# A change to a kernel

A Trainium2 kernel in raw Bass. Each change is traced through the code before it is run; then its result is given, and at the end why.

## The inputs

From the reference program:

~~~python
D_MODEL = 1024
BATCH = 1
SEQ = 512
DEPTH = 2
HEAD_DIM = 64
ROPE_THETA = 10000.0
EPS = 1e-6
N_MIXERS = 2
DIL_GROUPS = ((128, 1), (512, 4), (2048, 16))
N_DIL_GROUPS = len(DIL_GROUPS)
DIL_HEADS = D_MODEL // HEAD_DIM
DIL_WIDTH = DIL_HEADS * HEAD_DIM
DIL_IN = 3 * N_DIL_GROUPS * DIL_WIDTH + DIL_WIDTH
DIFF_HEADS = D_MODEL // HEAD_DIM // 2
DIFF_QK_DIM = HEAD_DIM
DIFF_V_DIM = 2 * HEAD_DIM
DIFF_WIDTH = DIFF_HEADS * DIFF_V_DIM
DIFF_QK_WIDTH = 2 * DIFF_HEADS * DIFF_QK_DIM
DIFF_IN = 2 * DIFF_QK_WIDTH + 2 * DIFF_WIDTH
Q_BLOCK = 128
N_DIL_LAYERS = (DEPTH + 1) // 2
N_DIFF_LAYERS = DEPTH // 2
DEPTH_2 = 1
CHUNK = 64
A_HEADS = 8
A_HEAD_DIM = 64
A_WIDTH = A_HEADS * A_HEAD_DIM
IDX_HEADS = 4
IDX_DIM = 64
TOPK_MAX = 256
REL_BUCKETS = 32
REL_MAX_DIST = 128
SSM_GROUPS = 16
SSM_GROUP_CH = 16
SSM_WIDTH = SSM_GROUPS * SSM_GROUP_CH
SSM_STATE = 64
DT_MIN = 0.001
DT_MAX = 0.1
MEM_TOKENS = 256
MEM_HEADS = 4
MEM_HEAD_DIM = 64
N_BRANCHES = 3
FFN_DIM = 2816
def setup_inputs(seed=0):
    out = dict(first_inputs(seed))
    for name, value in second_inputs(seed + 1).items():
        if name != "x":
            out[name + "_2"] = value
    return out
def setup_inputs(seed=0):
    import zlib
    import numpy as np
    out = dict(_drawn_inputs(seed))
    spreads = {}
    factors = {'diff_lambda_q2': 5.868,
     'diff_lambda_k2': 8.0,
     'ffn1_norm_2': 8.0,
     'mix_norm_2': 8.0,
     'a_q_gain_2': 8.0,
     'a_k_gain_2': 8.0,
     'rel_bias_2': 3.227,
     'ssm_lambda_re_2': 64.0,
     'ssm_lambda_im_2': 44.008,
     'ssm_log_dt_2': 48.264,
     'ssm_b_re_2': 62.32,
     'ssm_b_im_2': 62.656,
     'ssm_c_re_2': 63.424,
     'ssm_c_im_2': 62.68,
     'mem_norm_2': 8.0,
     'm_q_gain_2': 8.0,
     'm_k_gain_2': 8.0,
     'ffn2_norm_2': 22.655,
     'final_norm_2': 7.751,
     'diff_lambda_q1': 6.932,
     'diff_lambda_k1': 8.0}
    for name, (base, spread) in spreads.items():
        noise = np.random.default_rng([zlib.crc32(name.encode()), seed]).standard_normal(out[name].shape)
        drawn = base * np.exp(spread * noise) if base else spread * noise
        out[name] = __import__('jax').numpy.asarray(drawn.astype(out[name].dtype))
    for name, factor in factors.items():
        out[name] = (out[name] * factor).astype(out[name].dtype)
    return out
~~~

## The kernel

This version passes the check below. Parts that the changes do not touch are left out, as marked.

~~~python
import math
from collections import Counter, namedtuple
from contextlib import ExitStack
import numpy as np
import concourse.bass as bass
from concourse import mybir
P = 128
D = 1024
S = 512
NT = S // P
KC = D // P
KP = 2
# ... lines 13 to 15 left out
HD = 64
# ... lines 17 to 25 left out
MEM = 256
W_IN = 4548
TOPK = min(256, S // 4)
BUCKETS = 32
# ... lines 30 to 33 left out
AX = mybir.AxisListType
# ... lines 35 to 51 left out
for _name, _n in (("pre0", D), ("post0", D), ("pre1", D), ("post1", D), ("ffn1", D), ("memory", D), ("mix", D), ("ffn2", D),
                  ("final", D), ("subln", P), ("lq1", HD), ("lk1", HD), ("lq2", HD), ("lk2", HD)):
# ... lines 54 to 58 left out
CH = 8
NCH = S // CH
GC = 16
# ... lines 62 to 68 stand in the diff
Piece = namedtuple("Piece", "w k0 kq c0 n parted split step halves landed")
class Plan:
    def __init__(self):
        self.jobs, self.panels, self.steps, self.pieces = [], [], [], []
        self.count = Counter()
        self.bank = [0] * 8
        self.use_of = {}
# ... lines 76 to 81 left out
    def job(self, kind, *at, banks=()):
        n = self.count[kind]
        self.count[kind] += 1
        use = tuple(self.fill(b) for b in banks)
        self.use_of[kind, n] = use
        self.jobs.append(Job(kind, at, n, use))
        return use
# ... lines 89 to 94 left out
    def panel(self, kind, w, c0, cols, form, at=(), K=KC, src="x", k_first=0, halves=1, after=()):
        parted = src in ("x", "hidden")
        pi, n = len(self.panels), self.count["panel", kind]
        self.count["panel", kind] += 1
        use = tuple(self.fill(b) for b in range(4))
        if src != "x":
            needs = (after,) * 4
        elif form == "feature":
            needs = (tuple(v for part in self.parts for v in part),) * 4
        else:
            needs = self.parts
        self.panels.append(Panel(kind, at, n, w, cols, K, form, src, use, needs))
        for first in range(0, K, 2 * KP):
            s, last = len(self.steps), first + 2 * KP >= K
            pieces = [self.piece(w, k_first + k, min(KP, K - k), c0, cols, parted, halves) for k in (first, first + KP) if k < K]
            if last:
                end = ("filled3", use[3])
            else:
                self.n_step += 1
                end = ("stepped", self.n_step)
# ... lines 115 to 121 stand in the diff
        self.parts = self.parts[:n] + (((f"drained{b + 1}", use[1]),),) + self.parts[n + 1:]
def interleave(main, side, ratio=1.0, finish=True):
    owed = 0.0
    for _ in main:
        owed += ratio
        while owed >= 1.0:
            owed -= 1.0
            next(side, None)
    if finish:
        for _ in side:
            pass
def chain(*streams):
    for stream in streams:
        yield from stream
# ... lines 136 to 147 stand in the diff
def norm_to_parts(plan, next_name, ready):
    for n in range(NT + 2):
        if n < NT:
# ... lines 151 to 177 left out
def dilated_layer(plan):
# ... lines 179 to 190 left out
        for m, _ in enumerate(plan.panel("vt", w, 6 * D + c, 512, "feature", at=(u,))):
# ... lines 192 to 209 left out
    side = iter(())
    for u in range(6):
        interleave(projections(u), side, UNIT_RATIO)
        side = attention(u)
# ... lines 214 to 220 left out
def differential_layer(plan):
# ... lines 222 to 228 left out
    def attention(u):
        jobs = [(hh, i) for hh in range(4) for i in range(NT)]
        N = len(jobs)
# ... lines 232 to 243 left out
    side = iter(())
    for u in range(2):
        interleave(projections(u), side, 1.5)
        side = attention(u)
# ... lines 248 to 257 left out
def feed_forward(plan, w_in, w_out, side=iter(())):
# ... lines 259 to 267 left out
    use = plan.panels[-1].use
    return lambda n: (f"drained{n}", use[n])
def before_hybrid(plan):
    plan.job("mem_in")
    for _ in range(6):
# ... lines 273 to 282 left out
        use = tuple(plan.fill(b) for b in (4, 5)) if first == 0 else use
# ... lines 284 to 308 left out
    for _ in range(TABLE_PARTS):
        plan.job("table_part")
        yield
    for f in range(2):
        plan.job("k_make", f, banks=(4, 5))
# ... lines 314 to 316 left out
    for _ in range(6):
        yield
    for f in range(4):
        plan.job("p_turn", f, banks=(4 + f % 2,))
        yield
def hybrid(plan):
# ... lines 323 to 419 stand in the diff
        for c in range(2):
            plan.job("fetch", 2 + c)
            yield from plan.panel("fold", "w_glu", D + c * 512, 512, "feature", at=(c,), K=2, src="y", after=(("gelu_made", 2),))
            yield from plan.panel("glu", "w_glu", c * 512, 512, "feature", at=(c,), K=2, src="y")
    def gates():
        for n, c in enumerate((4, 5, 2, 3, 0, 1)):
            if n == 5:
                plan.job("fetch", 0)
                plan.job("fetch", 1)
# ... lines 429 to 441 stand in the diff
        run_all(plan.panel("merge", "w_o_a", c * 512, 512, "feature", at=(0, c), K=4, src="qa", after=after))
    plan.parts = ((("merged_parts", 8),),) * 4
    for c in range(2):
        run_all(plan.panel("w_out", "w_out", c * 512, 512, "tile", at=(c,)))
    use = plan.panels[-1].use
    return lambda n: (f"drained{n}", use[n])
def make_plan():
    plan = Plan()
# ... lines 450 to 471 left out
    def up(self, k=1):
        self.n += k
        return k
def program(nc, I, out):
    ctx = ExitStack()
    with ctx:
        def sb(name, shape, dt=F32):
# ... lines 479 to 497 left out
        arena = sb("arena", [P, ARENA])
        bank = [ctx.enter_context(nc.psum_tensor(f"bank{i}", [P, 512], F32)) for i in range(8)]
# ... lines 500 to 505 left out
        plan = make_plan()
        jobs, panels, steps, pieces, use_of = plan.jobs, plan.panels, plan.steps, plan.pieces, plan.use_of
        split_of = [q for q in pieces if q.parted]
        filled = [sem(f"filled{b}") for b in range(8)]
        drained = [sem(f"drained{b}") for b in range(8)]
# ... lines 511 to 515 left out
        v_step, a_step = sem("v_step"), sem("a_step")
# ... lines 517 to 532 left out
        def const(name, rows=P):
            a, b = CONSTS[name]
            return consts[0:rows, a:b]
# ... lines 536 to 538 left out
        def tile(a, i):
            return a[:, i * P:(i + 1) * P]
        ident = const("ident")
# ... lines 542 to 544 left out
        at = [0]
# ... lines 546 to 550 left out
        at = [0]
# ... lines 552 to 554 left out
        at = [0]
        Y, row, y_tmp = carve(at, NT, D), carve(at, D), carve(at, 2, D)
        at = [after_rope]
        E, f_pt, O, rowv = carve(at, 2, 2, S), carve(at, 2, S), carve(at, NT, D), carve(at, P + 4 * HD)
        f_stat, neg_lam, lam2, inv_den = small[:, 192:208], small[:, 208:209], small[:, 209:211], small[:, 216:224]
        at = [0]
        o_sq, o_gate = carve(at, NT, D), carve(at, NT, D)
        at = [2 * FH * S]
# ... lines 563 to 567 left out
        mem, mem_row, mem_tmp = carve(at, 2, D), carve(at, D), carve(at, D)
        memT, mem_kv = carve(at, KC, MEM), carve(at, 512)
# ... lines 570 to 572 left out
        at = [after_ff + 2304]
# ... lines 574 to 580 left out
        norm_stat = small[:, 128:192]
# ... lines 582 to 586 left out
        at = [0]
        merged = carve(at, KC, S)
        qaT, qmT, U, gate_temp, kaT = carve(at, 4, S), carve(at, 2, S), carve(at, 16, NCH), carve(at, 2, S), carve(at, S)
        VK, o_tok = carve(at, NT, HD), carve(at, 512)
        choose = carve(at, 2048)
        h_work = choose.rearrange("p (a h n) -> p a h n", a=2, h=2)
        kdup = choose[:, 0:1024].rearrange("p (a b c) -> p a b c", a=NT, b=2)
        proj_k = carve(at, NT, 388)
        tiles_at = at[0] - NT * 388
        assert at[0] <= after_ff
        at = [0]
        qiT, proj_q, kiT = carve(at, 2, S), carve(at, NT, 512), carve(at, S)
        assert at[0] <= KC * S
        proj_qm = gate_temp.rearrange("p a (b c) -> p (a b) c", b=2)
        yT = U.rearrange("p (h a) b -> p h (a b)", h=2)
        at = [after_ff]
        sel, _ = carve(at, 1280), carve(at, 0)
        z2 = carve(at, 2, S)
        at = [after_ff + 2304]
        h_pt = carve(at, 2, 2, S)
        uc_flat, X = carve(at, 2048), carve(at, 2, 8, NCH)
# ... lines 608 to 624 left out
        keep_use = {p.at[0]: p.use for p in panels if p.kind == "keep"}
# ... lines 626 to 640 left out
        mem_kept, mem_keyed, bias_stored = sem("mem_kept"), sem("mem_keyed"), sem("bias_stored")
        head_meaned, head_rstd_made = sem("head_meaned"), sem("head_rstd_made")
        coef_a, coef_v = sem("coef_a"), sem("coef_v")
        qm_normed, k_normed, q_normed = sem("qm_normed"), sem("k_normed"), sem("q_normed")
# ... lines 645 to 647 left out
        selected, limits_set = sem("selected"), sem("limits_set")
# ... lines 649 to 680 left out
        def tensor_program(T):
            def begin():
                T.wait_ge(consts_landed, 32)
            def empty(b, use):
                if use > 1:
                    T.wait_ge(drained[b], use - 1)
# ... lines 687 to 734 left out
            def d_score(job, u, hh):
                g, buf = u // 2, u % 2
                j, off = hh // 2, 64 * (hh % 2)
# ... lines 738 to 780 left out
            def f_score(job, u, hh, i):
                buf, nk = u % 2, (i + 1) * P
                T.wait_ge(roped, 48 + 8 * (u + 1))
                for c in range(2):
                    off = 64 * c
# ... lines 786 to 826 left out
            def mem_keys(job, n):
                T.wait_ge(mem_keyed, n + 1)
# ... lines 829 to 832 left out
            def bias_table(job):
                for m, (lo, hi) in enumerate(((0, 512), (512, 640))):
                    empty(4 + m, job.use[m])
                    T.matmul(bank[4 + m][0:8, 0:hi - lo], params[0:BUCKETS, PARAMS["rel_bias"][0]:PARAMS["rel_bias"][1]],
                             const("onehot", BUCKETS)[:, lo:hi], start=True, stop=True).then_inc(filled[4 + m], 1)
            def rows_of(g):
                return g // 2, slice(64 * (g % 2), 64 * (g % 2) + 64)
            def k_make(job, f):
                if f == 0:
                    T.wait_ge(tables_made, 1)
                for g2 in range(2):
                    b, rows = 4 + g2, slice(64 * g2, 64 * g2 + 64)
# ... lines 845 to 861 left out
            def bias_head(job, h):
                T.wait_ge(hank_landed[h % 2], 16 * (h // 2 + 1))
                empty(6, job.use[0])
                T.matmul(bank[6][:, :], const("exchange"), hank[:, h % 2, :], start=True, stop=True).then_inc(filled[6], 1)
            def m_score(job, i):
# ... lines 867 to 871 left out
                for j in range(2):
                    for c in range(2):
                        rows = slice(64 * c, 64 * c + 64)
# ... lines 875 to 884 left out
            def m_values(job, i):
                T.wait_ge(drained[7], use_of["m_turn", i][1])
                empty(7, job.use[0])
                for n in range(4):
                    h = 2 * (n % 2) + n // 2
                    for kb in range(2):
                        ins = T.matmul(bank[7][:, h * HD:(h + 1) * HD], tile(h_pt[:, i % 2, kb, :], n), mv[:, kb, h * HD:(h + 1) * HD],
                                       start=(kb == 0), stop=(kb == 1))
                ins.then_inc(filled[7], 1)
            def m_back(job, i):
                T.wait_ge(drained[7], use_of["m_values", i][0])
                empty(5, job.use[0])
# ... lines 897 to 913 stand in the diff
                    T.wait_ge(drained[5], use_of["q_turn", 2][0])
                    T.wait_ge(drained[6], use_of["q_turn", 3][0])
                for c in range(2):
                    empty(5 + c, job.use[c])
                for c in range(2):
                    rows = slice(64 * c, 64 * c + 64)
                    T.matmul(bank[5 + c][:, 0:nk], tile(qaT[rows, j, :], b), kaT[rows, 0:nk], start=True, stop=True).then_inc(filled[5 + c], 1)
# ... lines 921 to 932 stand in the diff
                    h = 2 * j + c
                    for k in range(b + 1):
                        ins = T.matmul(bank[4][:, h * HD:(h + 1) * HD], tile(h_pt[:, job.n % 2, c, :], k), VK[:, k, :], start=(k == 0), stop=(k == b))
                if j == 3:
                    ins.then_inc(filled[4], 1)
            def s_back(job, b):
                T.wait_ge(drained[4], use_of["s_values", 4 * b][0])
                empty(5, job.use[0])
                for j in range(4):
                    ins = T.transpose(tile(bank[5], j), tile(o_tok, j), ident)
# ... lines 943 to 951 left out
            def ss_in(job, comp):
# ... lines 953 to 955 left out
                for g in range(16):
                    pair, rows = rows_of(g)
                    ins = T.matmul(bank[4][rows, pair * NCH:(pair + 1) * NCH], PT[:, pair, comp, rows], U[:, g, :], start=True, stop=True)
                ins.then_inc(filled[4], 1)
            def ss_out(job, f):
# ... lines 961 to 964 left out
                rows = slice(64 * (f // 2), 64 * (f // 2) + 64)
# ... lines 966 to 980 left out
            for job in jobs:
# ... lines 982 to 1018 left out
                elif kind == "mem_kv":
# ... lines 1020 to 1023 left out
                    bias_table(job)
                elif kind == "k_make":
                    k_make(job, *a)
# ... lines 1027 to 1033 stand in the diff
                    turn_chunks(5, job.use[0], lambda n: kdup[:, n, 1, :])
                    turn_chunks(6, job.use[1], lambda n: kdup[:, n, 0, :])
# ... lines 1036 to 1042 stand in the diff
                elif kind == "m_turn":
                    m_turn(job, *a)
                elif kind == "m_values":
                    m_values(job, *a)
                elif kind == "i_score":
                    i_score(job, *a)
# ... lines 1049 to 1068 left out
        def vector_program(V):
# ... lines 1070 to 1073 left out
            def rope_rest(which, u, o, m):
                dst, b = (QT if which == "q" else KT)[:, u % 2, o, :], m % 2
                V.wait_ge(drained[o], pending_use[m])
                V.tensor_tensor(rope_b[:, b, :], rope_b[:, b, :], const("sin"), ALU.mult).then_inc(v_step, own.up())
# ... lines 1078 to 1086 left out
            def consume(p, o):
# ... lines 1088 to 1093 left out
                elif p.kind == "rope":
# ... lines 1095 to 1101 left out
                    V.tensor_tensor(rope_a[:, o % 2, :], psum, const("cos"), ALU.mult).then_inc(cosed, 1)
# ... lines 1103 to 1167 left out
            def d_score(job, u, hh):
# ... lines 1169 to 1172 left out
                if g == 0:
# ... lines 1174 to 1179 left out
                    V.tensor_reduce(st[:, 1:4, hh, ROW - 1], sc[:, P:896].rearrange("p (a b) -> p a b", a=3),
                                    AX.X, ALU.max, negate=True).then_inc(d_scored, 1)
                else:
# ... lines 1183 to 1185 left out
                    V.scalar_tensor_tensor(sc[:, 0:512].rearrange("p (a b) -> p a b", a=NT), bank[b][:, :].rearrange("p (a b) -> p a b", a=NT),
                                           HD ** -0.5, m.unsqueeze(1).to_broadcast([P, NT, P]), ALU.mult, ALU.add).then_inc(drained[b], 1)
# ... lines 1188 to 1190 left out
            def mix_tile(job, n):
# ... lines 1192 to 1198 left out
                V.tensor_reduce(mins, H[:, :, :, ROW - 1].rearrange("p g h -> p h g"), AX.X, ALU.min).then_inc(v_step, own.up())
                V.wait_ge(v_step, own.n)
                V.tensor_tensor(by_g(corr), mins.unsqueeze(1).to_broadcast([P, 3, DIL_HEADS]), H[:, :, :, ROW - 1], ALU.subtract).then_inc(corr_made, 1)
# ... lines 1202 to 1204 left out
                V.tensor_reduce(mins, dens.rearrange("p (g h) -> p h g", g=3), AX.X, ALU.add).then_inc(v_step, own.up())
# ... lines 1206 to 1208 left out
                V.tensor_tensor(by_g(corr), by_g(corr), mins.unsqueeze(1).to_broadcast([P, 3, DIL_HEADS]), ALU.mult).then_inc(weights_made, 1)
                V.wait_ge(weights_made, n + 1)
                for g in (0, 1):
                    w = corr[:, g * 16:(g + 1) * 16].unsqueeze(2).to_broadcast([P, DIL_HEADS, HD])
                    V.tensor_tensor(H[:, g, :, 0:HD], H[:, g, :, 0:HD], w, ALU.mult).then_inc(v_step, own.up())
# ... lines 1214 to 1217 left out
                V.tensor_tensor(m, H[:, 0, :, 0:HD], H[:, 1, :, 0:HD], ALU.add).then_inc(v_step, own.up())
                V.wait_ge(v_step, own.n)
                V.wait_ge(third_weighed, n + 1)
                V.tensor_tensor(m, m, H[:, 2, :, 0:HD], ALU.add).then_inc(heads_mixed, 1)
# ... lines 1222 to 1224 left out
            def lambda_():
                V.wait_ge(row_landed, 32)
                for m in range(2):
                    a = P + 2 * m * HD
                    V.tensor_tensor(rowv[:, a:a + HD], rowv[:, a:a + HD], rowv[:, a + HD:a + 2 * HD], ALU.mult).then_inc(v_step, own.up())
# ... lines 1230 to 1238 left out
            def f_score(job, u, hh, i):
                s, nk = job.n % 2, (i + 1) * P
# ... lines 1241 to 1245 left out
                V.tensor_reduce(f_stat[:, 4 * s:4 * s + 2], E[:, s, :, 0:nk], AX.X, ALU.max, negate=True).then_inc(f_scored, 1)
            def f_combine(job, u, hh, i):
                s, nk = job.n % 2, (i + 1) * P
# ... lines 1249 to 1256 left out
                V.scalar_tensor_tensor(E[:, s, 0, 0:nk], E[:, s, 1, 0:nk], den[:, 1:2], E[:, s, 0, 0:nk], ALU.mult, ALU.add).then_inc(f_combined, 1)
            def f_values(job, u, hh, i):
                if i == NT - 1:
                    h = 4 * u + hh
                    inv = inv_den[:, 4 * (hh % 2):4 * (hh % 2) + 4].unsqueeze(2).to_broadcast([P, NT, P])
                    V.wait_ge(filled[7], use_of["f_values", job.n - 3][0])
                    V.tensor_tensor(O[:, :, h * P:(h + 1) * P], bank[7][:, :].rearrange("p (a b) -> p a b", a=NT), inv, ALU.mult).then_inc(drained[7], 1)
            def o_tile(job, n):
                on = O[:, n, :].rearrange("p (h d) -> p h d", h=8)
                ss = small[:, 16 + 8 * n:24 + 8 * n]
                V.wait_ge(o_rstd_made, n + 1)
                V.tensor_tensor(on, on, ss.unsqueeze(2).to_broadcast([P, 8, P]), ALU.mult).then_inc(v_step, own.up())
# ... lines 1269 to 1283 stand in the diff
                V.wait_ge(mem_rstd_made, n + 1)
                V.wait_ge(row_landed, 64)
                V.scalar_tensor_tensor(mem[:, n, :], mem[:, n, :], stat, mem_row, ALU.mult, ALU.mult).then_inc(mem_normed, 1)
# ... lines 1287 to 1293 stand in the diff
                def step(method, *args):
                    V.wait_ge(v_step, own.n)
                    method(*args).then_inc(v_step, own.up())
# ... lines 1297 to 1317 left out
                ar, ai, _ = powers[0]
# ... lines 1319 to 1335 left out
                for k in range(9):
# ... lines 1337 to 1339 left out
                    if k < 8:
                        r2, i2, _ = powers[k + 1]
# ... lines 1342 to 1346 left out
            def tables():
# ... lines 1348 to 1376 left out
                for k in range(4):
                    n = 1 << k if k < 3 else 1
                    yield from multiply(span(V_out, 1 << k, (1 << k) + n), span(V_out, 0, n), powers[k][0:2], -1)
                V.drain().then_inc(tables_made, 1)
            def k_place():
                for g2 in range(2):
                    V.wait_ge(drained[4 + g2], use_of["k_make", 1][g2])
                t = table_tmp[0:GC, 0, 0:256].rearrange("p (g n) -> p g n", g=16)
                V.wait_ge(tables_made, 1)
                V.tensor_tensor(t, const("ident", GC)[:, 0:GC].unsqueeze(1).to_broadcast([GC, 16, GC]),
# ... lines 1387 to 1419 stand in the diff
                V.wait_ge(v_step, i_at[0])
                V.max(best, score).then_inc(v_step, own.up())
                V.wait_ge(v_step, own.n)
                V.match_replace(score, best, score, TAKEN).then_inc(v_step, own.up())
                i_at[0] = own.n
            def m_score(job, i):
# ... lines 1426 to 1431 left out
                V.tensor_scalar(nm, nm, HD ** -0.5, None, ALU.mult).then_inc(m_maxed, 1)
            def m_values(job, i):
# ... lines 1434 to 1439 left out
                V.tensor_tensor(o_mem[:, i % 2, :].rearrange("p (j c d) -> p j c d", j=2, c=2),
                                bank[7][:, 0:256].rearrange("p (j c d) -> p j c d", j=2, c=2),
                                den.rearrange("p (c j) -> p j c", c=2).unsqueeze(3).to_broadcast([P, 2, 2, HD]), ALU.mult).then_inc(drained[7], 1)
# ... lines 1443 to 1449 stand in the diff
                    V.scalar_tensor_tensor(h_work[:, m, c, 0:nk], bank[5 + c][:, 0:nk], HD ** -0.5, bias_sel[:, m, c, 0:nk], ALU.mult,
                                           ALU.add).then_inc(drained[5 + c], 1)
                for c in range(2):
# ... lines 1453 to 1455 left out
                V.tensor_reduce(s_max[:, 2 * m:2 * m + 2], h_work[:, m, :, 0:nk], AX.X, ALU.max, negate=True).then_inc(s_maxed, 1)
            def s_values(job, b, j):
                if j == 3:
# ... lines 1459 to 1465 left out
                    V.tensor_tensor(o_tok.rearrange("p (h d) -> p h d", h=8), bank[4][:, :].rearrange("p (h d) -> p h d", h=8),
                                    den.unsqueeze(2).to_broadcast([P, 8, HD]), ALU.mult).then_inc(drained[4], 1)
# ... lines 1468 to 1489 left out
            def gelu_a(half):
                y, z = yT[:, half, :], X[:, half].rearrange("p a b -> p (a b)")
                V.wait_ge(drained[4], use_of["ss_back", half][0])
# ... lines 1493 to 1497 left out
            def gelu_b(half):
                y, z = yT[:, half, :], X[:, half].rearrange("p a b -> p (a b)")
                V.wait_ge(gelu_tanhed, half + 1)
                V.scalar_tensor_tensor(y, z, 1.0, y, ALU.add, ALU.mult).then_inc(gelu_made, 1)
            for job in jobs:
# ... lines 1503 to 1538 left out
                elif kind == "d_values":
                    u, hh = a
                    V.wait_ge(filled[7], job.use[0])
                    V.tensor_copy(stage[:, u % 2, :, hh, 0:HD], bank[7][:, 0:NT * HD].rearrange("p (a b) -> p a b", a=NT)).then_inc(drained[7], 1)
# ... lines 1543 to 1554 left out
                elif kind == "o_scale":
# ... lines 1556 to 1558 left out
                    V.tensor_reduce(ss, o_sq[:, n, :].rearrange("p (h d) -> p h d", h=8), AX.X, ALU.add).then_inc(v_step, own.up())
# ... lines 1560 to 1570 left out
                elif kind == "tables":
                    for _ in parts:
                        pass
                    parts = tables()
                elif kind in ("coef_part", "table_part"):
                    next(parts, None)
                elif kind == "k_make" and a[0] == 0:
                    for _ in parts:
                        pass
# ... lines 1580 to 1601 stand in the diff
                    V.wait_ge(filled[7], job.use[1])
                    V.tensor_copy(h_pt[:, a[0] % 2, 1, :], bank[7][:, :]).then_inc(drained[7], 1)
                elif kind == "m_values":
# ... lines 1605 to 1612 stand in the diff
                    i_score(job, *a)
                elif kind == "i_top":
                    i_top(a[0])
                elif kind == "i_select":
# ... lines 1617 to 1619 left out
                    nk = (b + 1) * P
                    V.wait_ge(v_step, i_at[0])
                    V.tensor_scalar(sel[:, sel_at[b]:sel_at[b] + nk], choose[:, 0:nk], 0.9 * TAKEN, NEG, ALU.is_gt, ALU.mult).then_inc(selected, 1)
# ... lines 1623 to 1630 left out
        def scalar_program(A):
# ... lines 1632 to 1645 left out
            def consume(p, o):
# ... lines 1647 to 1687 left out
                elif p.kind == "keep":
                    A.wait_ge(filled[o], p.use[o])
                    if p.at[0] == "u":
                        A.copy(u_rows[:, o, :], psum[:, 0:256])
                        A.copy(proj_qm[:, o, :], psum[:, 256:512]).then_inc(drained[o], 1)
                        A.wait_ge(drained[o], p.use[o])
                        A.dma_start(scratch_u[o * P:(o + 1) * P, :], u_rows[:, o, :]).then_inc(u_stored, 16)
                    else:
                        if p.at[0] == "k":
                            A.copy(VK[:, o, :], psum[:, HD:2 * HD])
                            A.copy(proj_k[:, o, 0:HD], psum[:, 0:HD])
                            A.copy(proj_k[:, o, HD:], psum[:, 2 * HD:]).then_inc(drained[o], 1)
                        else:
                            A.copy(proj_q[:, o, :], psum).then_inc(drained[o], 1)
# ... lines 1702 to 1739 left out
            def f_exp(job, u, hh, i):
                s, nk = job.n % 2, (i + 1) * P
# ... lines 1742 to 1752 left out
            def mem_norm(n):
# ... lines 1754 to 1757 left out
                A.activation(mem_tmp, mem[:, n, :], ACT.Square, accum_out=small[:, 240 + 2 * n:241 + 2 * n]).then_inc(mem_squared, 1)
            def mem_keep(n, use):
                if n == 1:
                    A.wait_ge(mem_keyed, 1)
                    A.wait_ge(filled[6], use_of["mem_keys", 0][0])
                A.wait_ge(filled[4 + n], use[n])
                A.copy(mem_kv, bank[4 + n][:, :]).then_inc(drained[4 + n], 1)
# ... lines 1765 to 1793 left out
            def s_exp(job, b, j):
                m, nk = job.n % 2, (b + 1) * P
# ... lines 1796 to 1802 left out
            def load_bias(n):
                b, j = n // 4, n % 4
                nk = (b + 1) * P
# ... lines 1806 to 1811 left out
                A.dma_start(bias_sel[:, n % 2, :, 0:nk], scratch_table[2 * j:2 * j + 2, :, S - nk:S].rearrange("h p n -> p h n")).then_inc(bias_landed[n % 2], 16)
            for job in jobs:
# ... lines 1814 to 1859 left out
                elif kind == "f_turn":
                    nk = (a[2] + 1) * P
# ... lines 1862 to 1921 left out
                elif kind == "s_turn":
                    nk = (a[0] + 1) * P
# ... lines 1924 to 1950 left out
        def gpsimd_program(G):
            seen = Tally()
            rows = Tally()
# ... lines 1954 to 1965 left out
            def load_row(name, dst, landed_):
                a, b = ROWS[name]
                G.dma_start(dst, I["rows"][0, a:b].partition_broadcast(P)).then_inc(landed_, 16)
            def rstd(dst, meaned_, value, made_):
                G.wait_ge(meaned_, value)
                G.tensor_tensor(dst, dst, minus_half[:, 0:dst.shape[-1]], ALU.pow).then_inc(made_, 1)
            def head_rstd(stat):
                heads_done.up()
                rstd(stat, head_meaned, heads_done.n, head_rstd_made)
# ... lines 1975 to 1988 left out
            for job in jobs:
# ... lines 1990 to 2021 left out
                elif kind == "mix":
# ... lines 2023 to 2036 left out
                    G.tensor_tensor(H[:, 2, :, 0:HD], H[:, 2, :, 0:HD], w, ALU.mult).then_inc(third_weighed, 1)
                elif kind == "lambda":
                    G.dma_start(rowv, I["rows"][0, ROWS["subln"][0]:ROWS["lk2"][1]].partition_broadcast(P)).then_inc(row_landed, 16)
# ... lines 2040 to 2043 left out
                elif kind == "o_scale":
                    n = a[0]
                    rstd(small[:, 16 + 8 * n:24 + 8 * n], o_meaned, n + 1, o_rstd_made)
                    by_head = o_gate[:, n, :].rearrange("p (h d) -> p h d", h=8)
                    G.wait_ge(o_gate_landed, 16)
                    G.tensor_tensor(by_head, by_head, rowv[:, 0:P].unsqueeze(1).to_broadcast([P, 8, P]), ALU.mult).then_inc(o_gated, 1)
# ... lines 2050 to 2068 left out
                        G.dma_start(MT[GC * s:GC * (s + 1), :, GC * s:P], kernel_rows[:, :, 0:GC * (CH - s)]).then_inc(k_placed, 16)
                elif kind == "u_chunks":
                    G.wait_ge(u_stored, 16 * NT)
# ... lines 2072 to 2082 stand in the diff
                elif kind == "bias_load":
                    h = a[0]
                    if h == 0:
# ... lines 2086 to 2089 left out
                elif kind == "s_mask":
                    b, j = a
                    nk, m = (b + 1) * P, job.n % 2
# ... lines 2093 to 2095 left out
                    else:
                        G.wait_ge(selected, b)
                    G.tensor_tensor(bias_sel[:, m, :, 0:nk], bias_sel[:, m, :, 0:nk],
                                    sel[:, sel_at[b]:sel_at[b] + nk].unsqueeze(1).to_broadcast([P, 2, nk]), ALU.add).then_inc(bias_masked, 1)
# ... lines 2100 to 2113 left out
        def _(eng):
            sync_program(eng)
        @block.tensor
        def _(eng):
            tensor_program(eng)
        @block.vector
        def _(eng):
            vector_program(eng)
        @block.scalar
        def _(eng):
            scalar_program(eng)
        @block.gpsimd
        def _(eng):
            gpsimd_program(eng)
def shape_constants():
# ... lines 2129 to 2150 left out
    rel = np.arange(640) - 127 - 384
    half, exact = BUCKETS // 2, BUCKETS // 4
# ... lines 2153 to 2160 left out
def kernel(**inputs):
# ... lines 2162 to 2182 left out
    rows = np.concatenate([a["norm_pre"][0], a["norm_post"][0], a["norm_pre"][1], a["norm_post"][1], a["ffn1_norm_2"][0],
# ... lines 2184 to 2191 left out
    arrays, I = {}, {}
# ... lines 2193 to 2195 left out
        I[name] = nc.dram_tensor("in_" + name, v.shape, F32, kind="ExternalInput").ap()
# ... lines 2197 to 2200 left out
~~~

## The check

Each version is built for the chip and then run in the instruction-level simulator with its race detector on. The run must end, and the outputs must be finite and agree with the reference within bounds. A version can fail by a data race, a semaphore race, a deadlock, NaN or inf, wrong values, a read of memory that it has not written, or a refusal by the build. The simulator fills memory that was never written with NaN and refuses most reads of bytes that still belong to an earlier tile. The race detector takes semaphore waits and drains, with what follows from them, as order. Queue order serves between TensorE's matmuls and transposes, except in the row-tile case below; on another engine it does not order a compute instruction's write after an earlier compute instruction's read, whatever the distance. It also counts as data races, when nothing orders them, two engines on one PSUM bank and 32-partition quadrant, reads included; two matmuls from different row tiles of one tiling mode into one bank and quadrant; and two Pool instructions in which different Q7 cores both read or both write the same 16 partitions, the cores being counted from each operand's start partition. A wait on an engine's compute instruction covers its earlier compute instructions. Most reads of SBUF or PSUM bytes last written under another tensor's name are refused, padding included.

## Change 1, to the kernel above

~~~diff
--- before.py
+++ after.py
@@ -62,7 +62,7 @@
 KEPT = 2 * MEM + 2 * MEM
 COEF_PARTS, TABLE_PARTS = 18, 16
 UNIT_RATIO, GATE_RATIO = 0.85, 1.6
-HYBRID_RATIO = 1.45
+MAC_TIME, RAW_TIME, EARLY_SHARE = 2.7, 1.7, 0.8
 Job = namedtuple("Job", "kind at n use")
 Panel = namedtuple("Panel", "kind at n w cols K form src use needs")
 Step = namedtuple("Step", "panel pieces k0 last end ahead")
@@ -115,7 +115,7 @@
             self.steps.append(Step(pi, pieces, first, last, end, len(self.pieces) + 2))
             for b in range(4):
                 self.job("mac", s, b)
-                yield
+                yield MAC_TIME if parted else RAW_TIME
     def tile_parts(self, kind, n, *at):
         b = 4 + 2 * (n % 2)
         use = self.job(kind, n, *at, banks=(b, b + 1))
@@ -136,12 +136,21 @@
 def both(a, b):
     live = [a, b]
     while live:
+        room = 0.0
         for stream in list(live):
             try:
-                next(stream)
+                room += next(stream)
             except StopIteration:
                 live.remove(stream)
-        yield
+        yield room
+def spread(main, side):
+    room = 0.0
+    for wanted in side:
+        room += wanted
+        while room > 0.0:
+            room -= next(main, room)
+    for _ in main:
+        pass
 def run_all(stream):
     for _ in stream:
         pass
@@ -323,97 +332,97 @@
     w = "w_in"
     plan.job("h_begin")
     def turn_qm():
-        for i in range(NT):
-            plan.job("qm_norm", i)
-            yield
+        plan.job("qm_norm")
+        yield 5.0
         for j in range(2):
             plan.job("qm_turn", j, banks=(6 + j,))
-            yield
+            yield 0.5
     def turn_k():
-        for i in range(NT):
-            plan.job("k_norm", i)
-            yield
+        plan.job("k_norm")
+        yield 6.0
         plan.job("k_turn", banks=(5, 6))
-        yield
+        yield 1.0
         for j in range(2):
             plan.job("qi_turn", j, banks=(6 + j,))
-            yield
+            yield 1.0
     def turn_q():
-        for i in range(NT):
+        for i in range(2):
             plan.job("q_norm", i)
-            yield
+            yield 4.0
         for j in range(4):
             plan.job("q_turn", j, banks=(5 + j % 2,))
-            yield
+            yield 0.5
     def memory_heads():
         for n in range(NT + 2):
             if n < NT:
                 plan.job("m_score", n, banks=(5, 6))
-            yield
+            yield 1.8
             if 1 <= n <= NT:
                 plan.job("m_turn", n - 1, banks=(7, 7))
-            yield
+            yield 1.8
             if n >= 2:
                 plan.job("m_values", n - 2, banks=(7,))
-                yield
+                yield 1.2
                 plan.job("m_back", n - 2, banks=(5,))
-            yield
+            yield 0.5
     def choose_keys():
         for b in range(1, NT):
-            plan.job("i_score", b, banks=(5, 6, 5, 6))
-            yield
+            plan.job("i_score", b, 0, banks=(5, 6))
+            yield 2.0
+            plan.job("i_score", b, 1, banks=(5, 6))
+            yield 2.0
             for r in range(TOPK // 8):
                 plan.job("i_top", b, r)
-                yield
+                yield 0.36 * (b + 1)
             plan.job("i_select", b)
     def sparse_heads():
         jobs = [(b, j) for b in range(NT) for j in range(4)]
         N = len(jobs)
         plan.job("choose_first")
         plan.job("s_mask", *jobs[0])
-        yield
+        yield 3.0
         for n in range(N + 2):
+            wait = 0.8 + 0.3 * jobs[min(n, N - 1)][0]
             if n < N:
                 plan.job("s_score", *jobs[n], banks=(5, 6))
             if n + 1 < N:
                 plan.job("s_mask", *jobs[n + 1])
-            yield
+            yield wait
             if 1 <= n <= N:
-                plan.job("s_turn", *jobs[n - 1], banks=(7, 7))
-            yield
+                plan.job("s_turn", *jobs[n - 1], banks=(7, 6))
+            yield wait
             if n >= 2:
                 b, j = jobs[n - 2]
                 plan.job("s_values", b, j, banks=(4,) if j == 0 else ())
                 if j == 3:
-                    yield
+                    yield 0.5
                     plan.job("s_back", b, banks=(5,))
-            yield
+            yield wait
     def state_space():
-        yield
+        yield 3.0
         plan.job("u_order")
-        yield
+        yield 3.0
         for r in range(2):
             plan.job("ss_turn", r, banks=(4,))
-            yield
+            yield 1.0
         for comp in range(2):
             plan.job("ss_in", comp, banks=(4,))
-            yield
-        yield
+            yield 1.0
         for k in range(6):
             plan.job("ss_scan", k)
-            yield
-            yield
+            yield 4.2
+        yield 2.0
         for f in range(4):
             plan.job("ss_out", f, banks=(4,))
-            yield
-        yield
+            yield 1.0
+        yield 1.0
         for half in range(2):
             plan.job("ss_back", half, banks=(4,))
-            yield
+            yield 1.0
             plan.job("gelu_a", half)
-            yield
+            yield 2.0
             plan.job("gelu_b", half)
-            yield
+            yield 1.0
     def merges():
         for c in range(2):
             yield from plan.panel("merge", "w_o_m", c * 512, 512, "feature", at=(2, c), K=2, src="qm", after=needed["qm"])
@@ -429,13 +438,14 @@
             yield from plan.panel("tanh", w, 1476 + c * 512, 512, "feature", at=(c,))
     needed = {}
     def early():
-        yield from both(choose_keys(), chain(turn_qm(), state_space(), memory_heads(), turn_q()))
+        for room in both(choose_keys(), chain(turn_qm(), state_space(), memory_heads(), turn_q())):
+            yield EARLY_SHARE * room
         needed["qm"] = (("drained5", plan.use_of["m_back", NT - 1][0]),)
     run_all(plan.panel("keep", w, 512, 452, "tile", at=("k",)))
-    interleave(plan.panel("keep", w, 964, 512, "tile", at=("u",)), turn_k(), 1.0)
+    spread(plan.panel("keep", w, 964, 512, "tile", at=("u",)), turn_k())
     plan.job("u_chunks")
     main = chain(plan.panel("keep", w, 0, 512, "tile", at=("q",)), gates(), merges())
-    interleave(main, chain(early(), sparse_heads()), HYBRID_RATIO)
+    spread(main, chain(early(), sparse_heads()))
     after = (("drained5", plan.use_of["s_back", NT - 1][0]),)
     for c in range(2):
         plan.job("fetch", 4 + c)
@@ -897,17 +907,17 @@
                 for j in range(2):
                     ins = T.transpose(tile(bank[5], j), tile(o_mem[:, i % 2, :], j), ident)
                 ins.then_inc(filled[5], 1)
-            def i_score(job, b):
+            def i_score(job, b, j):
                 nk = (b + 1) * P
-                if b == 1:
+                if b == 1 and j == 0:
                     for m in range(2):
                         T.wait_ge(drained[6 + m], use_of["qi_turn", m][0])
                     T.wait_ge(drained[5], use_of["k_turn", 0][0])
-                for h in range(4):
-                    j, off, pb = h // 2, 64 * (h % 2), 5 + h % 2
-                    empty(pb, job.use[h])
-                    T.matmul(bank[pb][:, 0:nk], tile(qiT[off:off + 64, j, :], b), kiT[off:off + 64, 0:nk],
-                             start=True, stop=True).then_inc(filled[pb], 1)
+                for c in range(2):
+                    empty(5 + c, job.use[c])
+                for c in range(2):
+                    rows = slice(64 * c, 64 * c + 64)
+                    T.matmul(bank[5 + c][:, 0:nk], tile(qiT[rows, j, :], b), kiT[rows, 0:nk], start=True, stop=True).then_inc(filled[5 + c], 1)
             def s_score(job, b, j):
                 nk = (b + 1) * P
                 if job.n == 0:
@@ -921,12 +931,14 @@
             def s_turn(job, b, j):
                 T.wait_ge(s_exped, job.n + 1)
                 for c in range(2):
-                    empty(7, job.use[c])
+                    tb = 7 - c
+                    empty(tb, job.use[c])
                     for k in range(b + 1):
-                        ins = T.transpose(tile(bank[7], k), tile(h_work[:, job.n % 2, c, :], k), ident)
-                    ins.then_inc(filled[7], 1)
+                        ins = T.transpose(tile(bank[tb], k), tile(h_work[:, job.n % 2, c, :], k), ident)
+                    ins.then_inc(filled[tb], 1)
             def s_values(job, b, j):
-                T.wait_ge(drained[7], use_of["s_turn", job.n][1])
+                for c in range(2):
+                    T.wait_ge(drained[7 - c], use_of["s_turn", job.n][c])
                 if j == 0:
                     empty(4, job.use[0])
                 for c in range(2):
@@ -1027,7 +1039,7 @@
                 elif kind == "p_turn":
                     p_turn(job, *a)
                 elif kind == "qm_turn":
-                    T.wait_ge(qm_normed, NT)
+                    T.wait_ge(qm_normed, 1)
                     turn_chunks(6 + a[0], job.use[0], lambda n: proj_qm[:, n, a[0] * P:(a[0] + 1) * P])
                 elif kind == "k_turn":
                     T.wait_ge(k_normed, 1)
@@ -1036,7 +1048,7 @@
                 elif kind == "qi_turn":
                     turn_chunks(6 + a[0], job.use[0], lambda n: proj_k[:, n, 64 + a[0] * P:64 + (a[0] + 1) * P])
                 elif kind == "q_turn":
-                    T.wait_ge(q_normed, NT)
+                    T.wait_ge(q_normed, 2)
                     turn_chunks(5 + a[0] % 2, job.use[0], lambda n: proj_q[:, n, a[0] * P:(a[0] + 1) * P])
                 elif kind == "m_score":
                     m_score(job, *a)
@@ -1269,15 +1281,16 @@
                 V.wait_ge(v_step, own.n)
                 V.wait_ge(o_gated, n + 1)
                 V.tensor_tensor(O[:, n, :], O[:, n, :], o_gate[:, n, :], ALU.mult).then_inc(o_made, 1)
-            def norm_heads(a, heads_, stat, tmp, made_):
+            def norm_heads(a, stat, tmp, made_):
                 V.tensor_tensor(tmp, a, a, ALU.mult).then_inc(v_step, own.up())
                 V.wait_ge(v_step, own.n)
-                V.tensor_reduce(stat, tmp.rearrange("p (h d) -> p h d", h=heads_), AX.X, ALU.add).then_inc(v_step, own.up())
+                V.tensor_reduce(stat, tmp, AX.X, ALU.add).then_inc(v_step, own.up())
                 V.wait_ge(v_step, own.n)
                 V.tensor_scalar(stat, stat, 1.0 / HD, EPS, ALU.mult, ALU.add).then_inc(head_meaned, heads_meaned.up())
                 V.wait_ge(head_rstd_made, heads_meaned.n)
-                a3 = a.rearrange("p (h d) -> p h d", h=heads_)
-                V.tensor_tensor(a3, a3, stat.unsqueeze(2).to_broadcast([P, heads_, HD]), ALU.mult).then_inc(made_, 1)
+                V.tensor_tensor(a, a, stat.unsqueeze(2).to_broadcast([P, stat.shape[-1], HD]), ALU.mult).then_inc(made_, 1)
+            def by_head(a):
+                return a.rearrange("p (h d) -> p h d", d=HD)
             def mem_norm(n):
                 stat = small[:, 240 + 2 * n:241 + 2 * n]
                 mean_of((stat, stat), D, mem_squared, n + 1, mem_meaned)
@@ -1287,7 +1300,7 @@
             def mem_keep(n, use):
                 V.wait_ge(drained[4 + n], use[n])
                 V.tensor_copy(mv[:, n, :], mem_kv[:, 256:512])
-                norm_heads(mem_kv[:, 0:256], 4, norm_stat[:, 4 * n:4 * n + 4], mem_tmp[:, 0:256], mem_keyed)
+                norm_heads(by_head(mem_kv[:, 0:256]), norm_stat[:, 4 * n:4 * n + 4], by_head(mem_tmp[:, 0:256]), mem_keyed)
             def coefficients():
                 dt, th, mag, cs, sn, tmp1, tmp2, den, fr, fi = [c8(i) for i in range(10)]
                 lr, li = param("lam_re"), param("lam_im")
@@ -1387,33 +1400,34 @@
                                 param("ssm_d")[0:GC].unsqueeze(2).to_broadcast([GC, 16, GC]), ALU.mult).then_inc(v_step, own.up())
                 V.wait_ge(v_step, own.n)
                 V.tensor_tensor(kernel_rows[:, :, 0:GC], kernel_rows[:, :, 0:GC], t, ALU.add).then_inc(k_diagonal, 1)
-            def k_norm(i):
-                norm_heads(proj_k[:, i, 0:HD], 1, norm_stat[:, 32:33], choose[:, 1024:1024 + HD], v_step)
+            def k_norm():
+                norm_heads(proj_k[:, :, 0:HD], norm_stat[:, 32:36], by_head(choose[:, 1024:1280]), v_step)
                 own.up()
                 V.wait_ge(v_step, own.n)
                 for m, c0 in ((0, 0), (1, 320)):
                     for half in range(2):
-                        V.tensor_copy(kdup[:, i, m, half * HD:(half + 1) * HD], proj_k[:, i, c0:c0 + HD])
-            def i_score(job, b):
+                        V.tensor_copy(kdup[:, :, m, half * HD:(half + 1) * HD], proj_k[:, :, c0:c0 + HD])
+            def i_score(job, b, j):
                 nk = (b + 1) * P
                 score = choose[:, 0:nk]
-                if b > 1:
+                if b > 1 and j == 0:
                     V.wait_ge(selected, b - 1)
-                for h in range(4):
-                    pb = 5 + h % 2
-                    rel = choose[:, 1024 + (h % 2) * 512:1024 + (h % 2) * 512 + nk]
-                    V.wait_ge(filled[pb], job.use[h])
+                for c in range(2):
+                    pb, h = 5 + c, 2 * j + c
+                    rel = choose[:, 1024 + c * 512:1024 + c * 512 + nk]
+                    V.wait_ge(filled[pb], job.use[c])
                     V.tensor_scalar(rel if h else score, bank[pb][:, 0:nk], 0.0, w_idx[:, 4 * b + h:4 * b + h + 1], ALU.max,
                                     ALU.mult).then_inc(drained[pb], 1)
                     if h:
-                        V.wait_ge(drained[pb], job.use[h])
+                        V.wait_ge(drained[pb], job.use[c])
                         if h > 1:
                             V.wait_ge(v_step, i_at[0])
                         V.tensor_tensor(score, score, rel, ALU.add).then_inc(v_step, own.up())
                         i_at[0] = own.n
-                V.wait_ge(v_step, i_at[0])
-                V.tensor_tensor(score[:, nk - P:nk], score[:, nk - P:nk], const("mask_limit"), ALU.add).then_inc(v_step, own.up())
-                i_at[0] = own.n
+                if j:
+                    V.wait_ge(v_step, i_at[0])
+                    V.tensor_tensor(score[:, nk - P:nk], score[:, nk - P:nk], const("mask_limit"), ALU.add).then_inc(v_step, own.up())
+                    i_at[0] = own.n
             i_at = [0]
             def i_top(b):
                 score, best = choose[:, 0:(b + 1) * P], small[:, 216:224]
@@ -1443,7 +1457,9 @@
             def s_score(job, b, j):
                 m, nk = job.n % 2, (b + 1) * P
                 if job.n >= 2:
-                    V.wait_ge(filled[7], use_of["s_turn", job.n - 2][1])
+                    V.wait_ge(filled[6], use_of["s_turn", job.n - 2][1])
+                else:
+                    V.wait_ge(selected, NT - 1)
                 V.wait_ge(bias_masked, job.n + 1)
                 for c in range(2):
                     V.wait_ge(filled[5 + c], job.use[c])
@@ -1580,22 +1596,21 @@
                 elif kind == "k_place":
                     k_place()
                 elif kind == "qm_norm":
-                    i = a[0]
-                    if i == 0:
-                        V.wait_ge(drained[3], keep_use["u"][3])
-                    norm_heads(proj_qm[:, i, :], 4, norm_stat[:, 16 + 4 * (i % 2):20 + 4 * (i % 2)], qmT[:, i % 2, 0:256], qm_normed)
+                    V.wait_ge(drained[3], keep_use["u"][3])
+                    norm_heads(by_head(proj_qm.rearrange("p n c -> p (n c)")), norm_stat[:, 16:32], by_head(qmT.rearrange("p a b -> p (a b)")), qm_normed)
                 elif kind == "k_norm":
-                    if a[0] == 0:
-                        V.wait_ge(drained[3], keep_use["k"][3])
-                    k_norm(a[0])
+                    V.wait_ge(drained[3], keep_use["k"][3])
+                    k_norm()
                 elif kind == "k_turn":
                     V.tensor_scalar(w_idx.rearrange("p (n h) -> p n h", n=NT), proj_k[:, :, 384:388], HD ** -0.5 * 4 ** -0.5, None,
                                     ALU.mult).then_inc(k_normed, 1)
                 elif kind == "q_norm":
-                    if a[0] == 0:
+                    i = a[0]
+                    if i == 0:
                         V.wait_ge(drained[3], keep_use["q"][3])
                         V.wait_ge(filled[7], use_of["m_values", NT - 1][0])
-                    norm_heads(proj_q[:, a[0], :], 8, norm_stat[:, 48:56], h_pt[:, 0, 0, :], q_normed)
+                    norm_heads(by_head(proj_q[:, 2 * i:2 * i + 2, :].rearrange("p n c -> p (n c)")), norm_stat[:, 48 * i:48 * i + 16],
+                               by_head(h_pt[:, i].rearrange("p a b -> p (a b)")), q_normed)
                 elif kind == "m_score":
                     m_score(job, *a)
                 elif kind == "m_turn":
@@ -1605,8 +1620,8 @@
                     m_values(job, *a)
                 elif kind == "s_turn":
                     nk = (a[0] + 1) * P
-                    V.wait_ge(filled[7], job.use[1])
-                    V.tensor_copy(h_pt[:, job.n % 2, 1, 0:nk], bank[7][:, 0:nk]).then_inc(drained[7], 1)
+                    V.wait_ge(filled[6], job.use[1])
+                    V.tensor_copy(h_pt[:, job.n % 2, 1, 0:nk], bank[6][:, 0:nk]).then_inc(drained[6], 1)
                 elif kind == "s_values":
                     s_values(job, *a)
                 elif kind == "i_score":
@@ -2072,11 +2087,11 @@
                     G.dma_start(UC.rearrange("p s c -> p (s c)"), scratch_u.rearrange("(p s) c -> p (s c)", s=CH)).then_inc(u_landed, 16)
                     G.memset(X[:, :, :, 0:1], 0.0).then_inc(x_cleared, 1)
                 elif kind == "qm_norm":
-                    head_rstd(norm_stat[:, 16 + 4 * (a[0] % 2):20 + 4 * (a[0] % 2)])
+                    head_rstd(norm_stat[:, 16:32])
                 elif kind == "k_norm":
-                    head_rstd(norm_stat[:, 32:33])
+                    head_rstd(norm_stat[:, 32:36])
                 elif kind == "q_norm":
-                    head_rstd(norm_stat[:, 48:56])
+                    head_rstd(norm_stat[:, 48 * a[0]:48 * a[0] + 16])
                 elif kind == "choose_first":
                     G.wait_ge(filled[4], use_of["ss_in", 1][0])
                     G.tensor_copy(sel[:, 0:P], const("mask_limit")).then_inc(limits_set, 1)
~~~

### Trace

1. Hunks in order.
- Constants: `HYBRID_RATIO` becomes `MAC_TIME, RAW_TIME, EARLY_SHARE`.
- `panel` yields 2.7 or 1.7; `both` sums yields; `spread` is new.
- `hybrid`: yields carry times; one `qm_norm` and one `k_norm`, two `q_norm`; `i_score` is split by j on banks (5, 6); `s_turn` moves from banks (7, 7) to (7, 6).
- TensorE: `i_score(b, j)`, `s_turn`, `s_values`, waits on `qm_normed` 1 and `q_normed` 2.
- VectorE: `norm_heads` takes 3-D operands; `by_head`; `k_norm`, `i_score`, `s_score` waits, norm handlers, `s_turn` on bank 6.
- Pool: `head_rstd` ranges 16:32, 32:36, 0:16 and 48:64 of `norm_stat`.

2. Does the planner still run? `room -= next(main, room)` needs numbers. `panel` yields numbers, and the printed parts of gates and merges delegate to it. An exhausted main returns `room`, so the loop ends at 0. Every shown generator inside `both` yields floats. Some `before_hybrid` lines are left out; whether `both` is called there is not visible.

3. Is `needed["qm"]` set before merges reads it? `choose_keys`: b=1 gives 4+16*0.72=15.52, b=2 gives 21.28, b=3 gives 27.04, total 63.84. The other chain: 6 + 50.2 + 29.4 + 10 = 95.6. Times 0.8 is 127.55. Main before merges: keep q has 8 yields and six gate panels have 48, 56*2.7=151.2. Main has been pulled 48 times (129.6) when early ends, so merges starts later. `fetch` 0 also follows early, on the 49th pull.

4. First spread: `k_norm` is queued before any mac of keep u. It waits `drained[3]` for `keep_use["k"]`, whose panel was exhausted by `run_all`, so its macs are earlier jobs on every engine. `k_turn` fills only 5 and 6. `for _ in main: pass` finishes keep u before `qm_norm`, which waits `keep_use["u"][3]`. No cycle.

5. `norm_heads` shapes. k: a is `proj_k[:, :, 0:HD]` [P,4,64], tmp 256 columns, stat 32:36 is [P,4]. qm: `proj_qm` [P,4,256] flattens to 1024, then [P,16,64]; tmp is `qmT`, 2*512=1024; stat 16 wide. q: two rows of 512 give 1024; `h_pt[:, i]` gives 1024; stats 0:16 and 48:64, inside the 64 columns. mem: 256 gives [P,4,64], stat 4. All agree, and Pool names the same ranges in the same job order, one `head_meaned` each.

6. Does `minus_half[:, 0:dst.shape[-1]]` reach 16 columns? Earlier shown widths were at most 8. Its definition is left out. The printed views of `small` leave 224:240 unnamed, so 16 fits there, but that settles nothing. This remains open.

7. Scratch hazards. `qmT` is written by `qm_turn` only after TensorE waits `qm_normed` 1, the last instruction of the norm. `h_pt[:, 0]` and `h_pt[:, 1]` were read by `m_values`; `filled[7]` for `m_values` NT-1 is waited at i=0, and a wait covers TensorE's earlier reads, so i=1 is covered too. The later `s_turn` copies follow `s_score` 0, which waits on `q_turn` 2 and 3, which wait `q_normed` 2. Stats 0:8 were last read by `mem_keep`; TensorE's `mem_keys` waits `mem_keyed` n+1 and VectorE later waits on TensorE fills.

8. `k_norm` copies: `kdup` is 4*2*128=1024 columns, tmp starts at 1024, so they are disjoint. Sources 0:64 and 320:384 lie in 388. The norm result is waited through `v_step` after `own.up()`. `k_normed` comes from a later VectorE instruction, so TensorE's wait covers the copies.

9. `i_score`. (1,0): c=0 writes `score`, c=1 writes `rel` at 1536, waits `drained[6]`, which covers the c=0 write, then adds. (1,1): h=2 writes `rel` at 1024, waits its drain and `i_at[0]`, adds. h=3 rewrites 1536, whose h=1 reader was waited at h=2. Then the mask, under `if j:`, after a wait. b=3: the same with nk=512, ending at 2048. Other VectorE jobs between halves only raise `v_step`. Row tiles 0 and 64 go to different banks, each fill behind `empty`. `w_idx` column 4b+h is unchanged.

10. Bank 6 in sparse heads. Order in iteration n: `s_score` n fills 5,6; `s_turn` n-1 fills 7,6; `s_values` n-2. First trip n=1: TensorE `s_turn` 0 c=1 waits `drained[6]` from `s_score` 1, which VectorE performs before its own `s_turn` 0. That read needs `bias_masked` 2 and `filled`, neither of which depends on `s_turn` 0. Middle n=5: `s_score` 5 waits the bank 6 drain of `s_turn` 3, queued in iteration 4. Last n=17: `s_values` 15 waits `drained[7]` and `drained[6]` from `s_turn` 15, queued in iteration 16. No cycle.

11. Does `h_work` stay ordered? VectorE `s_score` n waits `filled[6]` of `s_turn` n-2; c=1 is transposed last, so this covers c=0. `h_pt` is rewritten after a fill of `s_turn` n, issued after `s_values` n-2; PSUM writes and matmuls complete in issue order per the Trainium skill's "TensorE: Matmul & The Clock Gate". ScalarE's `s_turn` copy and `s_exp` lines are left out; with `job.use[0]` still bank 7, the c=0 side needs no change.

12. The new `V.wait_ge(selected, NT - 1)` for jobs 0 and 1: `i_select` increments for b=1,2,3, giving 3, all queued on VectorE before sparse heads. It is reachable, and it orders `h_work` after the last read of `choose`.

13. Bank collisions: VectorE drains bank 6 and ScalarE bank 7, and TensorE refills each only after its drain. Both `drained[6]` increments in this phase are VectorE's, while `drained[7]` increments are separated by TensorE fills. No unordered pair appears.

14. Weighing. No printed line gives a failure. The riskiest new access is the second transpose group in bank 6 beside the score in bank 6; `empty(tb, job.use[c])` and the `7 - c` wait in `s_values` close it. Remaining doubt is the width of `minus_half` and left-out waits tied to `s_turn` uses. The forecast is a pass.

Verdict before the run: it passes the check (chance of passing: 79 in 100).

### Result

The version passed the check. It also gave the right result on a Trainium2 chip.

## Why change 1 passed

A near version failed with a data race:

~~~text
RaceCondition: Single-core race (core 0)
WRITE(arena) without proper synchronization with prior op READ(arena) which is DVE instruction #1289, but this WRITE is only synchronized with DVE instructions through #1288.
[cut]
~~~

From that version to this one:

~~~diff
--- before.py
+++ after.py
@@ -1459,4 +1459,6 @@
                 if job.n >= 2:
                     V.wait_ge(filled[6], use_of["s_turn", job.n - 2][1])
+                else:
+                    V.wait_ge(selected, NT - 1)
                 V.wait_ge(bias_masked, job.n + 1)
                 for c in range(2):
~~~

The easiest place to break is the reuse of `choose` as `h_work`. `i_select` for b=3 reads `choose[:, 0:nk]`. VectorE's `s_score` jobs 0 and 1 then write `h_work`, a view of `choose`, and for them `job.n >= 2` is false. Job 0 writes columns 0:128 and 512:640, and the first of these ranges lies in the 512 columns that `i_select` reads; job 1 writes from column 1024 on. By the check's rule, queue order on VectorE does not order a write after an earlier read.

In the old kernel `choose_keys` had 51 yields and `q_norm` was queued after 58. So `q_normed`, which TensorE awaited, came from VectorE instructions behind `i_select`, and the score fills carried that order back.

The change makes it 54 yields, with `q_norm` 0 and 1 queued on pulls 50 and 51 and the last `i_select` on pull 55. TensorE's `T.wait_ge(q_normed, 2)` therefore no longer covers that read.

The added `V.wait_ge(selected, NT - 1)` does: `selected` reaches 3 at the last `i_select`. Without it the near version raced on `arena` against DVE #1289, with order only through #1288. Likely #1289 is `i_select`'s `tensor_scalar` and #1288 the last `match_replace`, which `V.wait_ge(v_step, i_at[0])` covers. The message does not name the instructions. The near version on the chip: not run.

The trace in hindsight. Step 12 decided it: `selected` reaches 3, is reachable, and "orders `h_work` after the last read of `choose`". It did not derive why the wait had become necessary, namely that the last `i_select` is now queued behind both `q_norm` jobs. Step 14 placed the greatest risk in bank 6 instead. The sums 63.84, 95.6, 127.55, 129.6 and 151.2 recount. The result settles the doubt of step 6 (the width of `minus_half`) and those resting on left-out lines in step 2 (other callers of `both`) and step 11 (ScalarE's copy and `s_exp`).

To carry over. When a rescheduling merges or splits jobs, recount the queue positions: a wait on a later job of an engine may have been what ordered an aliased buffer's last read before its next write. Where that job moves ahead of the read, look for a direct wait on the reader's own semaphore.
